# A change to a kernel

A Trainium2 kernel in Tile. Each change is traced through the code before it is run; then its result is given, and at the end why.

## The inputs

From the reference program:

~~~python
D_MODEL = 1024
BATCH = 1
SEQ = 256
DEPTH = 1
N_HEADS = 16
HEAD_DIM = 64
ATTN_WIDTH = N_HEADS * HEAD_DIM
KV_LATENT = 128
IDX_HEADS = 8
IDX_DIM = 64
TOPK_MAX = 256
Q_BLOCK = 128
RNN_WIDTH = 1024
RNN_BLOCKS = 16
RNN_BLOCK_DIM = RNN_WIDTH // RNN_BLOCKS
CONV_WIDTH = 4
LRU_C = 8.0
NORM_EPS = 1e-6
SPLITS = (ATTN_WIDTH, KV_LATENT, IDX_HEADS * IDX_DIM, IDX_DIM, IDX_HEADS, ATTN_WIDTH, RNN_WIDTH, RNN_WIDTH, 2 * D_MODEL)
IN_WIDTH = sum(SPLITS)
ROPE_THETA = 500000.0
MLA_HEADS = 8
MLA_NOPE = 64
MLA_ROPE = 32
MLA_V = 64
KV_LORA = 4 * MLA_V
Q_LORA = 3 * KV_LORA
ATTN_Q_BLOCK = 128
MOBA_HEADS = 8
MOBA_HD = 64
MOBA_ROT = MOBA_HD // 4
MOBA_BLOCK = 256
MOBA_TOPK = 3
MOBA_Q_CHUNK = 32
N_GROUPS = 4
EXPERTS_PER_GROUP = 8
N_EXPERTS = N_GROUPS * EXPERTS_PER_GROUP
EXPERT_TOPK = 2
EXPERT_FF = 256
EXPERT_BLOCK = 256
IN_WIDTH_2 = sum(IN_SPLITS)
_drawn_inputs = setup_inputs
def setup_inputs(seed=0):
    out = dict(first_inputs(seed))
    for name, value in second_inputs(seed + 1).items():
        if name != "x":
            out[name + "_2"] = value
    return out
def setup_inputs(seed=0):
    import zlib
    import numpy as np
    out = dict(_drawn_inputs(seed))
    spreads = {}
    factors = {'b_merge': 8.0,
     'kv_norm_gain': 8.0,
     'idx_ln_bias': 3.736,
     'conv_b': 2.815,
     'b_rg_a': 30.679,
     'b_rg_x': 8.0,
     'attn_norm_2': 7.525,
     'q_norm_2': 8.0,
     'kv_norm_2': 6.637,
     'b_router_group_2': 64.0,
     'final_norm_2': 21.599,
     'ffn_norm_2': 8.0,
     'b_router_expert_2': 21.76}
    for name, (base, spread) in spreads.items():
        noise = np.random.default_rng([zlib.crc32(name.encode()), seed]).standard_normal(out[name].shape)
        drawn = base * np.exp(spread * noise) if base else spread * noise
        out[name] = jnp.asarray(drawn.astype(out[name].dtype))
    for name, factor in factors.items():
        out[name] = (out[name] * factor).astype(out[name].dtype)
    return out
~~~

## The kernel

This version passes the check below. Parts that the changes do not touch are left out, as marked.

~~~python
from contextlib import ExitStack
import numpy as np
import concourse.bass as bass
import concourse.tile as tile
from concourse import mybir
from concourse._compat import with_exitstack
F32 = mybir.dt.float32
F32R = mybir.dt.float32r
I32 = mybir.dt.int32
AF = mybir.ActivationFunctionType
ALU = mybir.AluOpType
AX = mybir.AxisListType
PSUM = bass.MemoryType.PSUM
P = 128
T = 256
D = 1024
EPS = 1e-6
NEG = -1e30
TAKEN = -3e38
SLOT = 32
FILL = -2e38
NBIG, NHL, NMO, NS2, SPARE, POOLDIV = 19, 6, 4, 7, 1, 3
SLOPES = [2.0 ** (-0.5 * (h + 1)) for h in range(16)]
PIECES = [("A", 1600), ("qi0", 2048), ("qi1", 2048), ("xr0", 2048), ("rg", 1024)]
# ... lines 25 to 35 left out
DENSE = [n for n, _ in PIECES]
# ... lines 37 to 41 left out
QUARTERS = [(0, T), (T, T), (2 * T, T), (3 * T, T)]
LAST = [(0, T), (T, T), (2 * T, T), (3 * T, P), (3 * T + P, P)]
COLS = dict(PIECES)
OFFS = {}
# ... lines 46 to 49 left out
WTOTAL = _o
V_NORM, V_BM, V_CW, V_CB, V_BA, V_BX, V_FIN = 0, 8, 24, 56, 64, 72, 80
V_GF, V_GA2, V_QN, V_KN, V_FFN, V_HS = 88, 96, 104, 110, 112, 120
NV = 128
R_KV, R_LG, R_LB, R_RB = 0, 128, 192, 256
NR = 292
C_ID, C_TRI, C_IOTA = 0, 128, 256
NCA = 288
B_CM, B_DIST, B_RA, B_RB = 0, 256, 512, 640
NCB = 704
@with_exitstack
def tile_two_blocks(ctx: ExitStack, tc: tile.TileContext, w, xT_d, vecs_d, rows_d, consa_d, consb_d, wr_d, lam_d, out_d):
    nc = tc.nc
    cst = ctx.enter_context(tc.tile_pool(name="cst", bufs=1))
    s2p = ctx.enter_context(tc.tile_pool(name="s2p", bufs=NS2))
    tiny = ctx.enter_context(tc.tile_pool(name="tiny", bufs=4))
    bigp = ctx.enter_context(tc.tile_pool(name="bigp", bufs=NBIG))
    hl_stack, right_stack = ExitStack(), ExitStack()
    hlp = [hl_stack.enter_context(tc.tile_pool(name="hlp", bufs=4)), right_stack.enter_context(tc.tile_pool(name="hl2", bufs=2, side="right"))]
    dn = right_stack.enter_context(tc.tile_pool(name="dn", bufs=1, side="right"))
    psum_stack = ExitStack()
    psp = psum_stack.enter_context(tc.tile_pool(name="psp", bufs=2, space=PSUM))
    live = [0]
    def gone(n):
        live[0] -= n
    def big(name, dt=F32, cols=2048):
        live[0] += 1
        return slot(name, dt, cols)
    def slot(name, dt=F32, cols=2048):
        return bigp.tile([P, cols], dt, tag="big", name=name)
    def big3(name, dt=F32, m=8):
        return big(name, dt).rearrange("p (m t) -> p m t", m=m)
    def s2(name, dt=F32, cols=512):
        return s2p.tile([P, cols], dt, tag="s2", name=name)
    def tn(n, name, dt=F32):
        return tiny.tile([P, n], dt, tag=f"tn{n}", name=name)
    def mmp(name):
        return psp.tile([P, 512], F32, tag="mm", name=name, bufs=3)
    def pst(name):
        return psp.tile([P, 512], F32, tag="t", name=name)
    def pso(name="po"):
        return psp.tile([P, 512], F32, tag="o", name=name, bufs=1)
# ... lines 92 to 94 left out
    def load(n, t, c0=0, c1=None):
        c = COLS[n]
        c1 = c1 or c
        nc.sync.dma_start(t[:, c0:c1], w[OFFS[n]:OFFS[n] + P * c].rearrange("(p c) -> p c", p=P)[:, c0:c1])
    ring = []
    extra = []
    opened = []
    def more_slots(stack, name, n, side):
        stack.close()
        pool = ctx.enter_context(tc.tile_pool(name=name, bufs=n, side=side, reuse_waits="tile"))
        extra.extend([pool] * n)
        opened.extend([pool] * n)
    def alloc(name):
        i = emitted[0] - len(DENSE)
        if i < 0:
            return slot(name)
        if len(ring) < NBIG - 1 + NMO:
            ring.append(extra.pop() if extra else bigp)
        return ring[i % (NBIG - 1 + NMO)].tile([P, 2048], F32, tag="big", name=name)
    def ensure(upto):
        while emitted[0] <= upto:
            n = order[emitted[0]]
            raw[n] = alloc("w_" + n)
            if n == "dn7_3":
                load(n, raw[n], 0, 1024)
                load(n, raw[n], 1024, 2048)
            else:
                load(n, raw[n])
            emitted[0] += 1
    def piece(name):
        i = order.index(name)
        ensure(max(i + 1, min(i - 1 + NBIG - live[0] - SPARE + len(opened), len(DENSE) - 1 + NBIG - 1 + len(opened))))
        return raw[name]
    xT = big3("xT")
    vecs = cst.tile([P, NV], F32, name="vecs")
    consa = cst.tile([P, NCA], F32, name="consa")
    consb = dn.tile([P, NCB], F32, name="consb")
    rows = cst.tile([P, NR], F32, name="rows")
# ... lines 133 to 135 left out
    for i in range(4):
        nc.sync.dma_start(xT[:, 2 * i:2 * i + 2, :], xT_d[:, 2 * i:2 * i + 2, :])
        load("A", raw["A"], 400 * i, 400 * i + 400)
    ident = consa[:, C_ID:C_ID + P]
    tri = consa[:, C_TRI:C_TRI + P]
    iota = consa[:, C_IOTA:C_IOTA + 32]
    cm = consb[:, B_CM:B_CM + T]
    dist = consb[:, B_DIST:B_DIST + T]
    ones = cst.tile([P, P], F32, name="ones")
    nc.vector.memset(ones, 1.0)
    nc.scalar.activation(cst.tile([P, 1], F32, name="warm"), ones[:, 0:1], AF.Exp)
    ropeA = consb[:, B_RA:B_RA + 128].rearrange("p (b c) -> p b c", b=2)
    ropeB = consb[:, B_RB:B_RB + 64].rearrange("p (b c) -> p b c", b=2)
    def vec(base, m):
        return vecs[:, base + m:base + m + 1]
    def rsqrt(v, n, y=None):
        if y is None:
            y = tn(n, "rs_y")
        t = tn(n, "rs_t")
        vh = tn(n, "rs_v")
        nc.vector.tensor_scalar(y.bitcast(I32), v.bitcast(I32), -0.5, float(0x5F3759DF), ALU.mult, ALU.add)
        nc.vector.tensor_scalar(vh, v, -0.5, None, ALU.mult)
        for _ in range(3):
            for i in range(n):
                nc.vector.scalar_tensor_tensor(t[:, i:i + 1], y[:, i:i + 1], vh[:, i:i + 1], y[:, i:i + 1], ALU.mult, ALU.mult)
            nc.vector.scalar_tensor_tensor(y, t, 1.5, y, ALU.add, ALU.mult)
        return y
    todo = []
    def tick(n=1):
        for _ in range(n):
            if todo:
                for f in todo.pop(0):
                    f()
    nsplit = [0]
    def split(view, nk, width, eng=None):
        hl = (hlp[1] if len(hlp) > 1 and nsplit[0] % 3 == 0 else hlp[0]).tile([P, 1024], F32R, tag="hl", name="hl")
        n = nk * width
        h, l = (hl[:, o:o + n].rearrange("p (k c) -> p k c", k=nk) for o in (0, 512))
        nsplit[0] += 1
        e = eng or (nc.gpsimd if nsplit[0] % POOLDIV == 0 else nc.vector)
        nc.scalar.activation(h, view, AF.Copy)
        e.tensor_tensor(l, view, h.bitcast(F32), ALU.subtract)
        return h, l
    def mm3(out, ah, al, bh, bl, ks, first=True, last=True):
        n = 3 * len(ks)
        i = 0
        for k in ks:
            for l_, r_ in ((ah, bh), (ah, bl)):
                nc.tensor.matmul(out, l_(k), r_(k), start=first and i == 0, stop=last and i == n - 1)
                i += 1
        for k in ks:
            nc.tensor.matmul(out, al(k), bh(k), start=first and i == 0, stop=last and i == n - 1)
            i += 1
    def at(t, off=0):
        return lambda k: t[:, off + k, :]
    def dense_fm(ps, name, rh, rl, nk=8, width=T, c0=0, late=False):
        wv = piece(name)[:, :nk * width].rearrange("p (k c) -> p k c", k=nk)
        def part(j, q):
            c = c0 + j * P
            h, l = split(wv[:, 4 * q:4 * q + 4, c:c + P], 4, P)
            return ps[:, j * T:(j + 1) * T], (lambda k: h[:, k - 4 * q, :]), (lambda k: l[:, k - 4 * q, :]), rh, rl
        if late:
            for j in range(2):
                mm3(*part(j, 0), range(4), j == 0, False)
            tick()
            parts = [part(j, 1) for j in range(2)]
            for ks in ((4, 5), (6, 7)):
                for j in range(2):
                    mm3(*parts[j], ks, False, j == 1 and ks[0] == 6)
        else:
            nq = nk // 4
            for j in range(2):
# ... lines 208 to 211 left out
    def dense_tm(pss, name, ah, al, nk=8, width=T):
        wv = piece(name)[:, :nk * width].rearrange("p (k c) -> p k c", k=nk)
        n = min(512 // width, nk)
        one = pss[0] is pss[1]
        for q in range(0, nk, n):
            h, l = split(wv[:, q:q + n, :], n, width)
            for b in range(2):
                mm3(pss[b][:, (b * T if one else 0):][:, :width],
                    lambda k: ah[:, k, b * P:(b + 1) * P], lambda k: al[:, k, b * P:(b + 1) * P],
                    lambda k: h[:, k - q, :], lambda k: l[:, k - q, :], range(q, q + n),
                    q == 0 and (b == 0 or not one), q + n == nk and (b == 1 or not one))
            if q + n == nk // 2:
                tick()
    def bcast_s(col, tag, name):
        pt = pst("pb")
        dg = s2("dg")
        for b in range(2):
            nc.vector.tensor_scalar(dg[:, b * P:(b + 1) * P], ident, col[:, b:b + 1], None, ALU.mult)
            nc.tensor.matmul(pt[:, b * P:(b + 1) * P], ones, dg[:, b * P:(b + 1) * P], start=True, stop=True)
        t = dn.tile([P, T], F32, tag=tag, name=name)
        nc.vector.tensor_copy(t, pt[:, :T])
        return t
    def token_sums(groups):
        pt = pst("pts")
        for i, sqs in enumerate(groups):
            for b in range(2):
                for n, sq in enumerate(sqs):
                    nc.tensor.matmul(pt[:, 2 * i + b:2 * i + b + 1], sq[:, b * P:(b + 1) * P], ones[:, 0:1], start=n == 0, stop=n == len(sqs) - 1)
        return pt
    def bc2(t, m):
        return t.unsqueeze(1).to_broadcast([P, m, T])
    def v3(t, m=2):
        return t[:, :m * T].rearrange("p (m t) -> p m t", m=m)
    def split_out(dst_h, dst_l, src):
        nc.scalar.activation(dst_h, src, AF.Copy)
        nc.vector.tensor_tensor(dst_l, src, dst_h.bitcast(F32), ALU.subtract)
    BLK = ((0, P), (P, 3 * P))
    def attend(q_of, k_of, mask, scales, v_of, done):
        pr = []
        pT = []
        def logits():
            pss = [psp.tile([P, 512], F32, tag="s", name="ps_s") for _ in range(2)]
            for b, (c0, c1) in enumerate(BLK):
                for hd in range(2):
                    nc.tensor.matmul(pss[hd][:, c0:c1], q_of(hd, b), k_of(hd, c1 - c0), start=True, stop=True)
            for hd in range(2):
                ps = pss[hd]
                lg = s2("lg")
                mx = tn(2, "mx")
                sm = tn(2, "sm")
                for b, (c0, c1) in enumerate(BLK):
                    nc.vector.tensor_tensor_reduce(lg[:, c0:c1], ps[:, c0:c1], mask[b], -scales[hd], 3e38, ALU.add, ALU.min, mx[:, b:b + 1])
                    nc.scalar.activation(lg[:, c0:c1], lg[:, c0:c1], AF.Exp, bias=mx[:, b:b + 1], scale=-1.0, accum_out=sm[:, b:b + 1])
                nc.vector.reciprocal(sm, sm)
                for b, (c0, c1) in enumerate(BLK):
                    nc.vector.tensor_scalar(lg[:, c0:c1], lg[:, c0:c1], sm[:, b:b + 1], None, ALU.mult)
                pr.append(lg)
        def transposes():
            for hd in range(2):
                pt = pst("pt")
                for i in range(3):
                    nc.tensor.transpose(pt[:, i * P:(i + 1) * P], pr[hd][:, i * P:(i + 1) * P], ident)
                t = s2("pT")
                nc.scalar.activation(t[:, :3 * P], pt[:, :3 * P], AF.Copy)
                pT.append(t)
        def values():
            po = pso()
            for hd in range(2):
                o = po[64 * hd:64 * hd + 64, :]
                nc.tensor.matmul(o[:, 0:T], v_of(hd, 0), pT[hd][:, 0:T], start=True, stop=False)
                nc.tensor.matmul(o[:, P:T], v_of(hd, 1), pT[hd][:, T:3 * P], start=False, stop=True)
            done(po)
        return logits, transposes, values
    def pairs(units):
        st = [[units[0][0]]]
        for m, u in enumerate(units):
            st += [[units[m + 1][0]] if m + 1 < len(units) else [], [u[1]], [u[2]]]
        return [x for x in st if x]
    xh = big3("xh", F32R)
# ... lines 291 to 294 left out
    for q in range(4):
        for k in range(2 * q, 2 * q + 2):
            if k % 2:
                nc.vector.tensor_scalar(xh[:, k, :], xT[:, k, :], vec(V_NORM, k), None, ALU.mult)
            else:
                nc.scalar.activation(xh[:, k, :], xT[:, k, :], AF.Copy, scale=vec(V_NORM, k))
            nc.vector.scalar_tensor_tensor(xl[:, k, :], xT[:, k, :], vec(V_NORM, k), xh[:, k, :].bitcast(F32), ALU.mult, ALU.subtract)
        h, l = split(wA[:, 2 * q:2 * q + 2, :], 2, 200, nc.vector)
# ... lines 303 to 308 left out
        if q < 3:
            nc.gpsimd.tensor_tensor(v3(sqk), x2k, x2k, ALU.mult)
        else:
            nc.scalar.activation(v3(sqk), x2k, AF.Square)
        if q:
            nc.gpsimd.tensor_tensor(sqf[:, 0:512], sqf[:, 0:512], sqk, ALU.add)
# ... lines 315 to 327 left out
    s_tok = cst.tile([P, 2], F32, name="s_tok")
    w8 = cst.tile([P, 16], F32, name="w8")
    def input_scale():
        pt = token_sums([[sqf[:, 0:T], sqf[:, T:2 * T]]])
        v = tn(2, "v")
        nc.vector.tensor_scalar(v, pt[:, 0:2], 1.0 / D, EPS, ALU.mult, ALU.add)
        rsqrt(v, 2, s_tok)
        gone(1)
        return bcast_s(s_tok, "u1f", "s_bc")
    def latent_and_key():
# ... lines 338 to 344 left out
        for b in range(2):
            nc.vector.scalar_tensor_tensor(junk[:, :P], zt[:, b * T:b * T + P], 1.0 / KV, zt[:, b * T:b * T + P], ALU.mult, ALU.mult, accum_out=va[:, b:b + 1])
            nc.vector.bn_stats(st6[:, 6 * b:6 * b + 6], zt[:, b * T + P:b * T + 192])
            nc.vector.bn_aggr(mv[:, 2 * b:2 * b + 2], st6[:, 6 * b:6 * b + 6])
# ... lines 349 to 358 left out
    def ck_transpose():
        ptA = pst("ptA")
        for b in range(2):
            nc.tensor.transpose(ptA[:, b * P:(b + 1) * P], kdup[:, b, :], ident)
        for b in range(2):
            nc.tensor.transpose(ptA[:, T + b * P:T + (b + 1) * P], ctok[:, b, :], ident)
        nc.vector.tensor_copy(kT, ptA[:, 0:T])
        nc.vector.tensor_copy(cT, ptA[:, T:2 * T])
# ... lines 367 to 373 left out
    def index_scores(m):
        pss = [psp.tile([P, 512], F32, tag="s", name="ps_i") for _ in range(2)]
        for b, (c0, c1) in enumerate(BLK):
            for hd in range(2):
                r0 = 64 * hd
                nc.tensor.matmul(pss[hd][:, c0:c1], qi[r0:r0 + 64, m, b * P:(b + 1) * P], kT[r0:r0 + 64, 0:c1 - c0], start=True, stop=True)
        for hd in range(2):
            j = 2 * m + hd
            rl = s2("rl")
            nc.scalar.activation(rl[:, :3 * P], pss[hd][:, :3 * P], AF.Relu, scale=0.125)
            for b, (c0, c1) in enumerate(BLK):
                prev = (cm[:, P:T] if b == 0 else cm) if j == 0 else sc[:, c0:c1]
                nc.vector.scalar_tensor_tensor(sc[:, c0:c1], rl[:, c0:c1], w8[:, 8 * b + j:8 * b + j + 1], prev, ALU.mult, ALU.add)
    dm = dn.tile([P, 512], F32, tag="u2", name="dm")
    wk = s2("wk")
    def pick(r):
        for b, (c0, c1) in enumerate(BLK):
            src = sc if r == 0 else wk
            m8 = tn(8, "m8")
            nc.vector.max(m8, src[:, c0:c1])
            nc.vector.match_replace(wk[:, c0:c1], m8, src[:, c0:c1], TAKEN)
        if r == 7:
            nc.vector.tensor_scalar(wk[:, :3 * P], wk[:, :3 * P], -2e30, NEG, ALU.is_gt, ALU.mult)
            nc.vector.tensor_tensor(dm[:, 0:P], wk[:, 0:P], dist[:, P:T], ALU.add)
            nc.vector.tensor_tensor(dm[:, P:3 * P], wk[:, P:3 * P], dist, ALU.add)
    kv = {}
    def head_k(i):
        if i == 0:
            kv["k"] = big3("kTs")
        uu = raw["ukuv"]
        ps = pst("p_uk")
        for j in range(2):
            m = 2 * i + j
            nc.tensor.matmul(ps[:, j * T:(j + 1) * T], uu[:, m * P:(m + 1) * P], cT, start=True, stop=True)
        for j in range(2):
            m = 2 * i + j
            nc.scalar.activation(kv["k"][:, m, :], ps[:, j * T:(j + 1) * T], AF.Copy, scale=vec(V_HS, m))
    def head_v(i):
        if i == 0:
            kv["v"] = big3("vv", m=2)
        uu = raw["ukuv"]
        for b in range(2):
            ps = pst("p_uv")
            nc.tensor.matmul(ps, cT[:, b * P:(b + 1) * P], uu[:, 1024 + 512 * i:1536 + 512 * i], start=True, stop=True)
            nc.scalar.activation(kv["v"][:, b, 512 * i:512 * i + 512], ps, AF.Copy)
        gone(2 * i)
    hb = cst.tile([P, 32], F32, name="hb")
    sp4 = cst.tile([P, 8], F32, name="sp4")
    nsp4 = cst.tile([P, 8], F32, name="nsp4")
    nc.vector.tensor_scalar(hb[:, 0:16], vecs[:, V_BM:V_BM + 16], 0.5, None, ALU.mult)
    nc.vector.tensor_scalar(hb[:, 16:32], vecs[:, V_BA:V_BA + 16], 0.5, None, ALU.mult)
    lam = cst.tile([P, 8], F32, name="lam")
# ... lines 426 to 435 left out
    gfa = cst.tile([P, 8], F32, name="gfa")
    nc.vector.tensor_tensor(gfa, vecs[:, V_GF:V_GF + 8], vecs[:, V_GA2:V_GA2 + 8], ALU.mult)
    live[0] += 2
    wr = cst.tile([P, 8, 36], F32, name="wr")
# ... lines 440 to 448 left out
    def rnn_conv(m):
        xr = xrt[m // 2][:, m % 2, :]
        xc = xcs[m] = s2("xc")
        nc.scalar.activation(xc[:, :T], xr[:, 3:259], AF.Identity, bias=vec(V_CB, m), scale=vec(V_CW, 3 * 8 + m))
        for kk in range(3):
            nc.vector.scalar_tensor_tensor(xc[:, :T], xr[:, kk:kk + T], vec(V_CW, kk * 8 + m), xc[:, :T], ALU.mult, ALU.add)
    def rnn_gate(m):
        xc = xcs[m]
        pg = pst("pg")
        for g in range(2):
            for r0 in (0, 64):
                r = slice(r0, r0 + 64)
                nc.tensor.matmul(pg[r, g * T:(g + 1) * T], rgv[r, m, g, :], xc[r, :T], start=True, stop=True)
        rt = s2("rt")
        for g in range(2):
# ... lines 464 to 472 left out
    def rnn_scan(m):
        if m == 0:
            nc.scalar.activation(yy, yy, AF.Sqrt, scale=1.0 / 16)
        nc.gpsimd.tensor_tensor(yy3[:, m, :], yy3[:, m, :], ix[:, m, :], ALU.mult)
        nc.vector.tensor_tensor_scan(ix[:, m, :], la[:, m, :], yy3[:, m, :], 0.0, ALU.mult, ALU.add)
        gone(2 * (m // 7))
    def L(f, *a):
        return lambda: f(*a)
    todo += [[ck_transpose], [L(index_scores, 0)], [L(index_scores, 1)], [L(index_scores, 2)], [L(index_scores, 3), L(rnn_conv, 0)]]
    for m in range(8):
        st = [[L(pick, m)], [L(rnn_gate, m)]]
        if m < 7:
            st[0].append(L(rnn_conv, m + 1))
        if m < 4:
            st[1].append(L(head_k, m))
        elif m < 6:
            st[1].append(L(head_v, m - 4))
        todo += st
    for i in range(4):
        ps = mmp("p_xr")
        dense_fm(ps, f"xr{i}", xhk, xlk)
        xr = s2("xr", cols=520).rearrange("p (m t) -> p m t", m=2)
        nc.gpsimd.memset(xr[:, :, 0:3], 0.0)
        nc.vector.tensor_tensor(xr[:, :, 3:259], v3(ps), bc2(s_bc, 2), ALU.mult)
# ... lines 497 to 505 left out
    def attn1(m):
        def done(po):
            if m == 0:
                att["o"] = big3("oT")
            nc.scalar.activation(att["o"][:, m, :], po[:, :T], AF.Copy, scale=0.5)
            gone(3 * (m // 7))
        return attend(lambda hd, b: qT[64 * hd:64 * hd + 64, m, b * P:(b + 1) * P],
                      lambda hd, n: kv["k"][64 * hd:64 * hd + 64, m, 0:n],
                      (dm[:, 0:P], dm[:, P:3 * P]), SLOPES[2 * m:2 * m + 2],
                      lambda hd, b: kv["v"][:, b, 64 * (2 * m + hd):64 * (2 * m + hd) + 64], done)
    st = pairs([attn1(m) for m in range(8)])
    for m in range(8):
        st[m].append(L(rnn_scan, m))
    todo += st
    def merge_gate(nm, base, i, dst):
        ps = mmp("p_" + nm)
        dense_fm(ps, f"{nm}{i}", xhk, xlk)
        g = s2("g")
        nc.vector.tensor_tensor(v3(g), v3(ps), bc2(s_bc, 2), ALU.mult)
        for j in range(2):
            m = 2 * i + j
            nc.scalar.activation(dst[:, m, :], g[:, j * T:(j + 1) * T], AF.Tanh, bias=hb[:, base + m:base + m + 1], scale=0.5)
        tick()
    def gated(nm, i, other, dh, dl):
        ps = mmp("p_" + nm)
        dense_fm(ps, f"{nm}{i}", xhk, xlk)
        sl = slice(2 * i, 2 * i + 2)
        g = s2("g")
        t = s2("gt")
        nc.vector.tensor_tensor(v3(g), v3(ps), bc2(s_bc, 2), ALU.mult)
        nc.scalar.activation(t, g, AF.Tanh, scale=0.5)
        nc.gpsimd.tensor_tensor(v3(g), v3(g), other()[:, sl, :], ALU.mult)
        nc.vector.scalar_tensor_tensor(t, t, 1.0, g, ALU.add, ALU.mult)
        split_out(dh[:, sl, :], dl[:, sl, :], v3(t))
        tick()
    tmr = big3("tmr")
# ... lines 542 to 579 left out
    sq1 = dn.tile([P, 512], F32, tag="u2", name="sq1")
    for i in range(4):
        ps = mmp("p_wo")
        dense_fm(ps, f"wo{i}", at(mixh), at(mixl), late=i == 0)
        for j in range(2):
            m = 2 * i + j
            x1 = xT[:, m, :]
            nc.vector.scalar_tensor_tensor(x1, ps[:, j * T:(j + 1) * T], 0.5, x1, ALU.mult, ALU.add)
            nc.scalar.activation(hh[:, m, :], x1, AF.Copy, scale=gfa[:, m:m + 1])
            nc.vector.scalar_tensor_tensor(hl_[:, m, :], x1, gfa[:, m:m + 1], hh[:, m, :].bitcast(F32), ALU.mult, ALU.subtract)
        for j in range(2):
            m = 2 * i + j
            q = s2("q") if m else sq1
            nc.scalar.activation(q[:, 0:T], xT[:, m, :], AF.Square)
            nc.scalar.activation(q[:, T:2 * T], xT[:, m, :], AF.Square, scale=vec(V_GF, m))
            if m:
                nc.gpsimd.tensor_tensor(sq1, sq1, q[:, :512], ALU.add)
    gone(2)
    s1 = cst.tile([P, 2], F32, name="s1")
    s12 = cst.tile([P, 2], F32, name="s12")
    sbc = {}
    def block2_scale():
        pt = token_sums([[sq1[:, 0:T]], [sq1[:, T:2 * T]]])
        v = tn(2, "v")
        nc.vector.tensor_scalar(v, pt[:, 0:2], 1.0 / D, EPS, ALU.mult, ALU.add)
        rsqrt(v, 2, s1)
        v2 = tn(2, "v2")
        nc.vector.tensor_tensor(v2, s1, s1, ALU.mult)
        nc.vector.scalar_tensor_tensor(v2, v2, 1.0 / D, pt[:, 2:4], ALU.mult, ALU.mult)
        nc.vector.tensor_scalar(v2, v2, EPS, None, ALU.add)
        nc.vector.tensor_tensor(s12, rsqrt(v2, 2), s1, ALU.mult)
    def block2_bcast():
        sbc["12"] = bcast_s(s12, "u1f", "s12_bc")
        sbc["1"] = bcast_s(s1, "u1e", "s1_bc")
# ... lines 614 to 616 left out
    sq2 = dn.tile([P, 2, T], F32, tag="u2", name="sq2")
    for i in range(4):
        ps = mmp("p_cq")
        dense_fm(ps, f"cq{i}" if i < 3 else "ckv", hhk, hlk, late=i == 0)
        if i == 1:
            block2_scale()
        for j in range(2):
            m = 2 * i + j
            g = vec(V_QN, m)
            p_ = ps[:, j * T:(j + 1) * T]
            nc.scalar.activation(cqp[:, m, :], p_, AF.Copy, scale=g)
            nc.vector.scalar_tensor_tensor(cql[:, m, :], p_, g, cqp[:, m, :].bitcast(F32), ALU.mult, ALU.subtract)
        q = s2("q")
        nc.scalar.activation(q[:, :512], ps, AF.Square)
        if i in (0, 3):
            nc.gpsimd.tensor_tensor(sq2[:, i // 3, :], q[:, 0:T], q[:, T:2 * T], ALU.add)
        else:
            for j in range(2):
                nc.gpsimd.tensor_tensor(sq2[:, 0, :], sq2[:, 0, :], q[:, j * T:(j + 1) * T], ALU.add)
# ... lines 636 to 638 left out
    def put_o(which, m, po):
        if m == 0:
            obo[which] = big3("o" + which, F32R)
        split_out(obo[which][:, m, :], obo[which][:, 4 + m, :], po[:, :T])
        gone((3 if which == "a" else 2) * (m // 3))
    def rope_tm(X, H, rot, tab, eng=None):
        eng = eng or nc.vector
        half = rot // 2
        t = s2("rope")[:, :H * rot].rearrange("p (h r) -> p h r", h=H)
        bc = lambda a, n: a.unsqueeze(1).to_broadcast([P, H, n])
        eng.tensor_tensor(t[:, :, 0:half], X[:, :, half:rot], bc(tab[:, rot:rot + half], half), ALU.mult)
        eng.tensor_tensor(t[:, :, half:rot], X[:, :, 0:half], bc(tab[:, rot + half:2 * rot], half), ALU.mult)
        eng.tensor_tensor(X, X, bc(tab[:, 0:rot], rot), ALU.mult)
        eng.tensor_tensor(X, X, t, ALU.add)
    krt = dn.tile([P, 2, 32], F32, name="krt")
    sqk = cst.tile([P, 4], F32, name="sqk")
# ... lines 655 to 657 left out
    krf = dn.tile([32, T], F32, tag="u1g", name="krf")
    nc.scalar.activation(krf, ps[0:32, 0:T], AF.Copy)
    def key_rope():
        pt = pst("ptk")
        for b in range(2):
            nc.tensor.transpose(pt[:, 32 * b:32 * b + 32], krf[:, b * P:(b + 1) * P], ident[0:32, 0:32])
        for b in range(2):
            nc.vector.tensor_scalar(krt[:, b, :], pt[:, 32 * b:32 * b + 32], s12[:, b:b + 1], None, ALU.mult)
            rope_tm(krt[:, b, :].unsqueeze(1), 1, 32, ropeA[:, b, :])
    def latent_scales():
        s12q = tn(2, "s12q")
        nc.vector.tensor_tensor(s12q, s12, s12, ALU.mult)
        pt = token_sums([[sq2[:, 0, :]], [sq2[:, 1, :]]])
        vq = tn(4, "vq")
        for i, dim in ((0, 768), (1, 256)):
            nc.vector.scalar_tensor_tensor(vq[:, 2 * i:2 * i + 2], s12q, 1.0 / dim, pt[:, 2 * i:2 * i + 2], ALU.mult, ALU.mult)
        nc.vector.tensor_scalar(vq, vq, EPS, None, ALU.add)
        rq = rsqrt(vq, 4)
        for i in range(2):
            nc.vector.tensor_tensor(sqk[:, 2 * i:2 * i + 2], rq[:, 2 * i:2 * i + 2], s12, ALU.mult)
# ... lines 678 to 680 left out
    for i in range(3):
# ... lines 682 to 688 left out
        for b in range(2):
            nc.scalar.activation(qtm[:, b, i * T:(i + 1) * T], ps[:, b * T:(b + 1) * T], AF.Copy, scale=sqk[:, b:b + 1])
        tick()
    wv = piece("ukv").rearrange("p (k c) -> p k c", k=2)
    for i in range(2):
        hl2 = [split(wv[:, k:k + 1, 512 * i:512 * i + 512], 1, 512) for k in range(2)]
        for b in range(2):
# ... lines 696 to 698 left out
            p4 = ps.rearrange("p (h c) -> p h c", h=4)
            nc.scalar.activation(ktm[:, b, 4 * i:4 * i + 4, 0:64], p4[:, :, 0:64], AF.Copy, scale=sqk[:, 2 + b:3 + b])
            nc.scalar.activation(vm[:, b, 256 * i:256 * i + 256].rearrange("p (h c) -> p h c", h=4), p4[:, :, 64:128], AF.Copy, scale=sqk[:, 2 + b:3 + b])
        tick()
    gone(2)
    def mla_rope(b):
        rope_tm(qtm[:, b, :].rearrange("p (h c) -> p h c", c=96)[:, :, 64:96], 8, 32, ropeA[:, b, :])
        nc.gpsimd.tensor_copy(ktm[:, b, :, 64:96], krt[:, b, :].unsqueeze(1).to_broadcast([P, 8, 32]))
    mla = {}
    def mla_T(i):
        if i == 0:
            mla["q"] = big3("qTm")
            mla["k"] = big3("kTm")
        for src, dst in ((qtm, mla["q"]), (ktm.rearrange("p b h c -> p b (h c)"), mla["k"])):
            pt = pst("ptm")
            for j in range(2):
                for b in range(2):
                    c = (2 * i + j) * 96
                    nc.tensor.transpose(pt[0:96, j * T + b * P:j * T + (b + 1) * P], src[:, b, c:c + 96], ident)
            nc.vector.tensor_copy(dst[0:96, 2 * i:2 * i + 2, :], v3(pt)[0:96])
        gone(2 * (i // 3))
    def attn_mla(m):
        return attend(lambda hd, b: mla["q"][0:96, 2 * m + hd, b * P:(b + 1) * P],
                      lambda hd, n: mla["k"][0:96, 2 * m + hd, 0:n],
                      cmask, [96.0 ** -0.5] * 2,
                      lambda hd, b: vm[:, b, 64 * (2 * m + hd):64 * (2 * m + hd) + 64],
                      lambda po: put_o("a", m, po))
# ... lines 726 to 729 left out
    for m in range(1, 4):
        st[3 * m - 3].append(L(mla_T, m))
    todo += st
    qkt = big3("qkt", m=2)
    vb = big3("vb", m=2)
    for i in range(6):
        ps = mmp("p_qkv")
        dense_tm((ps, ps), f"{'qkv'[i // 2]}b{i % 2}", hh, hl_)
        for b in range(2):
            dst = qkt[:, b, i * T:(i + 1) * T] if i < 4 else vb[:, b, (i - 4) * T:(i - 3) * T]
            nc.scalar.activation(dst, ps[:, b * T:(b + 1) * T], AF.Copy, scale=s12[:, b:b + 1])
        tick()
    tok = {}
    def residual(i, b):
        if i == 0 and b == 0:
            tok["x2"] = big3("x2", m=2)
        if b == 0:
            for j in range(4):
                m = 4 * i + j
                nc.vector.scalar_tensor_tensor(xT[:, m, :], xT[:, m, :], vec(V_GF, m), sbc["1"], ALU.mult, ALU.mult)
        pt = pst("ptx")
        for j in range(4):
            nc.tensor.transpose(pt[:, j * P:(j + 1) * P], xT[:, 4 * i + j, b * P:(b + 1) * P], ident)
        nc.scalar.activation(tok["x2"][:, b, 512 * i:512 * i + 512], pt, AF.Copy)
        gone(i * b)
    def moba_rope(b):
        rope_tm(qkt[:, b, :].rearrange("p (h c) -> p h c", c=64)[:, :, 0:16], 16, 16, ropeB[:, b, :])
    def moba_T(i):
        if i == 0:
            kv["m"] = big3("qkT")
        pt = pst("ptq")
        for j in range(2):
            for b in range(2):
                c = (2 * i + j) * P
                nc.tensor.transpose(pt[:, j * T + b * P:j * T + (b + 1) * P], qkt[:, b, c:c + P], ident)
        nc.vector.tensor_copy(kv["m"][:, 2 * i:2 * i + 2, :], v3(pt))
        gone(i // 3)
    def attn_moba(m):
        return attend(lambda hd, b: kv["m"][64 * hd:64 * hd + 64, m, b * P:(b + 1) * P],
                      lambda hd, n: kv["m"][64 * hd:64 * hd + 64, 4 + m, 0:n],
                      cmask, [64.0 ** -0.5] * 2,
                      lambda hd, b: vb[:, b, 64 * (2 * m + hd):64 * (2 * m + hd) + 64],
                      lambda po: put_o("b", m, po))
# ... lines 773 to 777 left out
    def gate2(nm, i, dst):
        ps = mmp("p_" + nm)
        dense_fm(ps, f"{nm}{i}", hhk, hlk)
        g = s2("g")
        nc.vector.tensor_tensor(v3(g), v3(ps), bc2(sbc["12"], 2), ALU.mult)
        nc.scalar.activation(dst[:, 2 * i:2 * i + 2, :], v3(g), AF.Tanh, scale=0.5)
        tick()
    def out2(which, i, j):
        ps = mmp("p_o" + which)
        o = obo[which]
        dense_fm(ps, f"o{which}{i}", at(o), at(o, 4), 4, 512, T * j)
        return ps, slice(4 * i + 2 * j, 4 * i + 2 * j + 2)
    tga = big3("tga")
    for i in range(2):
# ... lines 792 to 802 left out
    tick(len(todo))
    x2 = tok["x2"]
    hlp.pop()
    more_slots(right_stack, "mo1", 2, "right")
    m2h = big3("m2h", F32R)
    m2l = big3("m2l", F32R)
    for i in range(2):
        for j in range(2):
            ps, m = out2("b", i, j)
            mt = s2("mt")
            nc.vector.scalar_tensor_tensor(v3(mt), tgb[:, m, :], 1.0, v3(ps), ALU.add, ALU.mult)
            (nc.vector if i * j else nc.gpsimd).tensor_tensor(v3(mt), v3(mt), tga[:, m, :], ALU.add)
            split_out(m2h[:, m, :], m2l[:, m, :], v3(mt))
    gone(3)
    def rtile(n, name, dt=F32):
        return cst.tile([P, 2, n], dt, name="r_" + name)
# ... lines 819 to 824 left out
    trir = cst.tile([P, 2, P], F32R, name="trir")
    nc.gpsimd.tensor_copy(trir[:, 0, :], tri)
    nc.gpsimd.tensor_copy(trir[:, 1, :], ones)
    ssx = cst.tile([P, 2, 4], F32, name="ssx")
    s3 = cst.tile([P, 2], F32, name="s3")
    pwarm = mmp("pwarm")
    def keep_warm(t, n):
        nc.tensor.matmul(pwarm[:, 0:T], ones, t.unsqueeze(1).to_broadcast([P, T // n, n]), start=True, stop=True)
    plg = [pso("plg"), psp.tile([P, 512], F32, tag="s", name="plg")]
    vpre = tn(2, "vpre")
    for i in range(4):
        last = i == 3
        pss = [mmp("p_w2"), psp.tile([P, 512], F32, tag="s", name="p_w2")] if last else [mmp("p_w2")] * 2
        dense_tm(pss, f"w2{i}", m2h, m2l)
        for b in range(2):
            xs = x2[:, b, i * T:(i + 1) * T]
            nc.vector.scalar_tensor_tensor(xs, pss[b][:, (0 if last else b * T):][:, :T], 0.5, xs, ALU.mult, ALU.add)
            j2 = s2("j2")
            nc.scalar.activation(j2[:, :T], xs, AF.Square, accum_out=ssx[:, b, i:i + 1])
            pt = pst("ptr")
            for j in range(2):
                k = 2 * i + j
                nc.tensor.transpose(pt[:, j * P:(j + 1) * P], x2[:, b, k * P:(k + 1) * P], ident)
            t = s2("x2T")
            nc.vector.tensor_copy(t[:, :T], pt[:, :T])
# ... lines 850 to 852 left out
            if last:
                vx = tn(1, "vx")
                nc.vector.scalar_tensor_tensor(vx, ssx[:, b, 3:4], 1.0 / D, vpre[:, b:b + 1], ALU.mult, ALU.add)
                keep_warm(x2[:, b, i * T:(i + 1) * T], T)
                rsqrt(vx, 1, s3[:, b:b + 1])
                nc.vector.scalar_tensor_tensor(lg[:, b, 0:36], plg[b][:, 0:36], s3[:, b:b + 1], rows[:, R_RB:R_RB + 36], ALU.mult, ALU.add)
# ... lines 859 to 884 left out
    pp = pst("p_pos")
    nc.tensor.matmul(pp[:, 0:32], trir[:, 0, :], Aa[:, 0, :], start=True, stop=True)
    nc.tensor.matmul(pp[:, 32:64], trir[:, 1, :], Aa[:, 0, :], start=True, stop=False)
    nc.tensor.matmul(pp[:, 32:64], trir[:, 0, :], Aa[:, 1, :], start=False, stop=True)
    pc = pst("p_cnt")
    nc.tensor.matmul(pc[:, 0:32], trir[:, 1, :], Aa[:, 0, :], start=True, stop=False)
    nc.tensor.matmul(pc[:, 0:32], trir[:, 1, :], Aa[:, 1, :], start=False, stop=True)
    far = rtile(32, "far")
    nc.vector.tensor_scalar(far, ex[:, :, 0:32], TAKEN, 4096.0, ALU.not_equal, ALU.mult)
# ... lines 894 to 911 left out
    nri = cst.tile([P, 1], I32, name="nri")
    def rounds():
        cmx = tn(1, "cmx")
        nc.vector.tensor_reduce(cmx, pc[:, 0:32], AX.X, ALU.max)
        thr = tn(8, "thr")
        nc.vector.tensor_scalar(thr[:, 0:7], iota[:, 1:8], float(SLOT), cmx, ALU.mult, ALU.is_lt)
        nrf = tn(1, "nrf")
        nc.vector.tensor_reduce(nrf, thr[:, 0:7], AX.X, ALU.add)
        nc.vector.tensor_copy(nri, nrf)
    gain2 = [vecs[:, V_FFN + 2 * i:V_FFN + 2 * i + 2].unsqueeze(2).to_broadcast([P, 2, P]) for i in range(4)]
    def one_hot(name, q):
        G = s2(name, cols=256).rearrange("p (b e s) -> p b e s", b=2, e=4)
        for b in range(2):
            sh = [P, 4, SLOT]
            nc.vector.tensor_tensor(G[:, b], pos[:, b, 4 * q:4 * q + 4].unsqueeze(2).to_broadcast(sh), iota.unsqueeze(1).to_broadcast(sh), ALU.is_equal)
        return G
    def gather(q, psm):
        G = one_hot("G", q).rearrange("p b e s -> p b (e s)")
        xg = [s2("xe").rearrange("p (k s) -> p k s", k=4) for _ in range(2)]
        def part(i):
            px = psm.tile([P, 512], F32, tag="m", name="px", bufs=3)
            for j in range(2):
                for b in range(2):
                    k = 2 * i + j
                    nc.tensor.matmul(px[:, j * P:(j + 1) * P], x2[:, b, k * P:(k + 1) * P], G[:, b], start=b == 0, stop=b == 1)
            nc.vector.tensor_tensor(xg[i // 2][:, i % 2 * 2:i % 2 * 2 + 2, :], px[:, :T].rearrange("p (k s) -> p k s", k=2), gain2[i], ALU.mult)
        def scales():
            pn = psm.tile([P, 512], F32, tag="m", name="pn", bufs=3)
            for b in range(2):
                nc.tensor.matmul(pn[:, 0:1], G[:, b], s3[:, b:b + 1], start=b == 0, stop=b == 1)
            ss = tn(2, "ss")
            nc.vector.tensor_scalar(ss[:, 0:1], pn[:, 0:1], 0.5, None, ALU.mult)
            nc.vector.tensor_tensor(ss[:, 1:2], ss[:, 0:1], ss[:, 0:1], ALU.mult)
            return ss
        return part, scales, xg
    def spread(q, psm, Ww):
        GW = one_hot("GW", q)
        for b in range(2):
            nc.vector.tensor_tensor(GW[:, b], GW[:, b], Ww[:, b, 4 * q:4 * q + 4].unsqueeze(2).to_broadcast([P, 4, SLOT]), ALU.mult)
        pw = psm.tile([P, 512], F32, tag="m", name="pw", bufs=3)
        for b in range(2):
            nc.tensor.transpose(pw[:, b * P:(b + 1) * P], GW[:, b].rearrange("p e s -> p (e s)"), ident)
        gwT = s2("gwT")
        nc.scalar.activation(gwT[:, :T], pw[:, :T], AF.Copy, scale=2.0)
        return gwT
    def products(q, get, psm, part, scales, xg, fresh):
        pgu = psm.tile([P, 512], F32, tag="g", name="pgu", bufs=1)
        ss = None if fresh else scales()
        for k in range(8):
            if fresh and k % 2 == 0:
                part(k // 2)
            wgu = get(f"gu{q}_{k}")
            for j in range(4):
                nc.tensor.matmul(pgu[32 * j:32 * j + 32, :], xg[k // 4][:, k % 4, 32 * j:32 * j + 32], wgu[:, 512 * j:512 * j + 512], start=k == 0, stop=k == 7, tile_position=(0, 32 * j))
        ss = ss or scales()
        th = s2("th")
        nc.scalar.activation(th[:, :T], pgu[:, :T], AF.Tanh, scale=ss[:, 0:1])
        nc.vector.scalar_tensor_tensor(th[:, :T], th[:, :T], 1.0, pgu[:, :T], ALU.add, ALU.mult)
        nc.vector.scalar_tensor_tensor(th[:, :T], th[:, :T], ss[:, 1:2], pgu[:, T:2 * T], ALU.mult, ALU.mult)
        return th
    def hidden(psm, th):
        ph = psm.tile([P, 512], F32, tag="m", name="ph", bufs=3)
        for i in range(2):
            nc.tensor.transpose(ph[:, i * P:(i + 1) * P], th[:, i * P:(i + 1) * P], ident)
        hT_ = s2("hT_")
        nc.vector.tensor_copy(hT_[:, :T], ph[:, :T])
        return hT_
    def outputs(q, get, psm, hT_, gwT, add):
        def down(c, n):
            py = psm.tile([P, 512], F32, tag="m", name="py", bufs=3)
            wd = get(f"dn{q}_{c // T}")
            o = 8 * (c % T)
            for kf in range(2):
                for j in range(4):
                    nc.tensor.matmul(py[32 * j:32 * j + 32, 0:n], hT_[:, kf * P + 32 * j:kf * P + 32 * j + 32], wd[:, o:o + n], start=kf == 0, stop=kf == 1, tile_position=(0, 32 * j))
                    o += n
            ys = s2("ys")
            nc.vector.tensor_copy(ys[:, :n], py[:, :n])
            return ys
        def sums(c, n, ys):
            for b in range(2):
                add(b, c, n, gwT[:, b * P:(b + 1) * P], ys[:, :n])
        if q == 7:
            for c, n in LAST:
                sums(c, n, down(c, n))
        else:
            ys = down(*QUARTERS[0])
            for i, (c, n) in enumerate(QUARTERS):
                nxt = down(*QUARTERS[i + 1]) if i < 3 else None
                sums(c, n, ys)
                ys = nxt
    def store(xg, ssf):
        vp = tn(2, "vp")
        sf = tn(2, "sf")
        nc.vector.tensor_reduce(vp, ssf[:, :, 0:4], AX.X, ALU.add)
        nc.vector.tensor_scalar(vp, vp, 1.0 / D, EPS, ALU.mult, ALU.add)
        for b in range(2):
            vf = tn(1, "vf")
            nc.vector.scalar_tensor_tensor(vf, ssf[:, b, 4:5], 1.0 / D, vp[:, b:b + 1], ALU.mult, ALU.add)
            rsqrt(vf, 1, sf[:, b:b + 1])
        for b in range(2):
            for i in range(2):
                sl = slice(512 * i, 512 * i + 512)
                if i:
                    nc.scalar.activation(xg[:, b, sl], xg[:, b, sl], AF.Copy, scale=sf[:, b:b + 1])
                else:
                    nc.vector.tensor_scalar(xg[:, b, sl], xg[:, b, sl], sf[:, b:b + 1], None, ALU.mult)
                (nc.scalar if i else nc.sync).dma_start(out_d[b * P:(b + 1) * P, sl], xg[:, b, sl])
    def add_to(pool, xo, b, c, n, lhsT, rhs):
        pa = pool.tile([P, 512], F32, tag="m", name="pa", bufs=3)
        nc.tensor.matmul(pa[:, :n], lhsT, rhs, start=True, stop=True)
        sl = slice(c, c + n)
        nc.vector.tensor_tensor(xo[:, b, sl], xo[:, b, sl], pa[:, :n], ALU.add)
    def finish(xo, xg, fin, ssf, b, c, n):
        sl = slice(c, c + n)
        j2 = s2("j2")
        i = [c for c, _ in LAST].index(c)
        nc.scalar.activation(j2[:, :n], xo[:, b, sl], AF.Square, accum_out=ssf[:, b, i:i + 1])
        nc.gpsimd.tensor_tensor(xg[:, b, sl], xo[:, b, sl], fin[:, sl], ALU.mult)
    def final_gain(psm):
        fin = big("fin")[:, 0:D]
        for i in range(2):
            dg = s2("dgf")
            pf = psm.tile([P, 512], F32, tag="m", name="pf", bufs=3)
            for j in range(4):
                sl = slice(j * P, (j + 1) * P)
                nc.vector.tensor_scalar(dg[:, sl], ident, vec(V_FIN, 4 * i + j), None, ALU.mult)
            nc.tensor.matmul(pf, ones, dg[:, 0:512], start=True, stop=True)
            nc.scalar.activation(fin[:, 512 * i:512 * i + 512], pf, AF.Copy)
        return fin
    ssf = cst.tile([P, 2, 5], F32, name="ssf")
    psum_stack.close()
    with tc.tile_pool(name="psm", bufs=1, space=PSUM) as psm:
        acc = []
        def add(q):
            def f(b, c, n, lhsT, rhs):
                nc.tensor.matmul(acc[0][:, b, c // 512, c % 512:c % 512 + n], lhsT, rhs, start=q == 0 and c % 512 == 0, stop=q == 6 and c % 512 == T)
            return f
        def add_last(b, c, n, lhsT, rhs):
            add_to(psm, xo, b, c, n, lhsT, rhs)
            finish(xo, xg, fin, ssf, b, c, n)
        def get(n):
            return raw[n]
        th = products(0, get, psm, *gather(0, psm), True)
        Ww = weights()
        rounds()
        gwT = spread(0, psm, Ww)
        acc.append(psm.tile([P, 2, 2, 512], F32, tag="acc", name="acc", bufs=1))
        for q in range(1, 8):
            part, scales, xe = gather(q, psm)
            for i in range(4):
                part(i)
            hT_ = hidden(psm, th)
            th = products(q, get, psm, part, scales, xe, False)
            nxt = spread(q, psm, Ww)
            if q == 5:
                fin = final_gain(psm)
            outputs(q - 1, get, psm, hT_, gwT, add(q - 1))
            gwT = nxt
        hT_ = hidden(psm, th)
        xo = big3("xo", m=2)
        xg = big3("xg", m=2)
        for b in range(2):
            for i in range(2):
                sl = slice(512 * i, 512 * i + 512)
                nc.vector.tensor_tensor(xo[:, b, sl], x2[:, b, sl], acc[0][:, b, i, :], ALU.add)
        outputs(7, get, psm, hT_, gwT, add_last)
        store(xg, ssf)
    nrv = nc.values_load(nri[0:1, 0:1], min_val=0, max_val=7)
    with tc.For_i(0, nrv, 1):
        with tc.tile_pool(name="psl", bufs=1, space=PSUM) as psl:
            nc.vector.tensor_scalar(pos, pos, -float(SLOT), None, ALU.add)
            for q in range(8):
                def get_again(n):
                    if n not in again:
                        again[n] = big("l_" + n)
                        load(n, again[n])
                    return again[n]
                def add_again(b, c, n, lhsT, rhs):
                    add_to(psl, xo, b, c, n, lhsT, rhs)
                    if q == 7:
                        finish(xo, xg, fin, ssf, b, c, n)
                again = {}
                th = products(q, get_again, psl, *gather(q, psl), True)
                outputs(q, get_again, psl, hidden(psl, th), spread(q, psl, Ww), add_again)
            store(xg, ssf)
KV = 128
def _kcols(a, k):
    return a.reshape(k, P, a.shape[1]).transpose(1, 0, 2)
def _constants():
    f = np.float32
    ca = np.zeros((P, NCA), f)
    p = np.arange(P)[:, None]
    ca[:, C_ID:C_ID + P] = np.eye(P)
    ca[:, C_TRI:C_TRI + P] = p < np.arange(P)[None, :]
    ca[:, C_IOTA:C_IOTA + 32] = np.arange(32)[None, :]
    j = np.arange(T)[None, :]
    d = j - p - P
    cb = np.zeros((P, NCB), f)
    cb[:, B_CM:B_CM + T] = np.where(d <= 0, 0.0, NEG)
    cb[:, B_DIST:B_DIST + T] = np.where(d <= 0, d, NEG)
    for rot, base in ((32, B_RA), (16, B_RB)):
        half = rot // 2
        inv = np.power(500000.0, -np.arange(half, dtype=np.float64) / half).astype(f)
        ang = (np.arange(T, dtype=f)[:, None] * inv[None, :]).astype(f).astype(np.float64)
        c, s = np.cos(ang).astype(f), np.sin(ang).astype(f)
        tab = np.concatenate([c, c, -s, s], axis=1).reshape(2, P, 2 * rot)
        cb[:, base:base + 4 * rot] = tab.transpose(1, 0, 2).reshape(P, 4 * rot)
    return ca, cb
def _pack(i):
    i = {k: np.asarray(v) for k, v in i.items()}
    f = np.float32
    win = _kcols(i["w_in"][0], 8)
    out = {}
    out["A"] = np.concatenate([win[:, :, 1024:1152], win[:, :, 1664:1736]], axis=2)
    def blocks(name, a, n, width=T):
        for j in range(n):
            out[f"{name}{j}"] = a[:, :, j * width:(j + 1) * width]
    blocks("qi", win[:, :, 1152:1664], 2)
    blocks("xr", win[:, :, 2760:3784], 4)
    blocks("q", win[:, :, 0:1024], 4)
    blocks("ga", win[:, :, 1736:2760], 4)
    blocks("gr", win[:, :, 3784:4808], 4)
    blocks("ma", win[:, :, 4808:5832], 4)
    blocks("mr", win[:, :, 5832:6856], 4)
    uk = i["w_uk"][0].transpose(1, 0, 2).reshape(P, 1024)
    uv = i["w_uv"][0].transpose(1, 0, 2).reshape(P, 1024)
    out["ukuv"] = np.concatenate([uk, uv], axis=1)
    rg = np.stack([i[nm][0].reshape(8, P, 64) for nm in ("w_rg_a", "w_rg_x")], axis=1)
    out["rg"] = rg.transpose(2, 0, 1, 3)
    blocks("rp", _kcols(i["w_rnn_proj"][0], 8), 4)
    blocks("ap", _kcols(i["w_attn_proj"][0], 8), 4)
    blocks("wo", _kcols(i["w_out"][0], 8), 4)
    w2 = _kcols(i["w_in_2"][0], 8)
    blocks("cq", w2[:, :, 0:768], 3)
    out["ckv"] = w2[:, :, 768:1024]
# ... lines 1148 to 1159 left out
    for q in range(8):
        for k in range(8):
            r = slice(k * P, (k + 1) * P)
            e = slice(4 * q, 4 * q + 4)
            out[f"gu{q}_{k}"] = np.concatenate([wg[e, r], wu[e, r]], axis=2).transpose(1, 0, 2)
        for h in range(4):
            s = 2 if q == 7 and h == 3 else 1
            a = wd[4 * q:4 * q + 4, :, h * T:(h + 1) * T].reshape(4, 2, P, s, T // s)
            out[f"dn{q}_{h}"] = a.transpose(2, 3, 1, 0, 4)
# ... lines 1169 to 1172 left out
    def put(base, a):
        a = a.reshape(-1, P).T
        vecs[:, base:base + a.shape[1]] = a
# ... lines 1176 to 1196 left out
def kernel(**inputs):
# ... lines 1198 to 1200 left out
    from concourse.bass_utils import run_bass_kernel_spmd as _run
    nc = _bacc.Bacc("TRN2", target_bir_lowering=False, num_devices=1)
    arrays, args = {}, []
    for name, a in _pack(inputs):
        a = np.ascontiguousarray(a)
        arrays[f"in_{name}_dram"] = a
        args.append(nc.dram_tensor(f"in_{name}_dram", a.shape, _mybir.dt.from_np(a.dtype), kind="ExternalInput").ap())
    args.append(nc.dram_tensor("out_0_dram", (T, D), _mybir.dt.float32, kind="ExternalOutput").ap())
    with _tile.TileContext(nc, schedule_with_timeline_sim=True) as tc:
        tile_two_blocks(tc, *args)
    r = _run(nc, [arrays], core_ids=[0])
    return r.results[0]["out_0_dram"].reshape(1, T, D)
~~~

## The check

Each version is built for the chip and then run in the instruction-level simulator with its race detector on. The run must end, and the outputs must be finite and agree with the reference within bounds. A version can fail by a data race, a semaphore race, a deadlock, NaN or inf, wrong values, a read of memory that it has not written, or a refusal by the build. The simulator fills memory that was never written with NaN and refuses most reads of bytes that still belong to an earlier tile. Tile gives a tile its slot at its first write; tiles of one tag take their slots in the order in which the code first writes them, while other ready work may be reordered; a deadlock over slots is found when the kernel is built. The race detector takes semaphore waits and drains, with what follows from them, as order. Queue order serves between TensorE's matmuls and transposes, except in the row-tile case below; on another engine it does not order a compute instruction's write after an earlier compute instruction's read, whatever the distance. It also counts as data races, when nothing orders them, two engines on one PSUM bank and 32-partition quadrant, reads included; two matmuls from different row tiles of one tiling mode into one bank and quadrant; and two Pool instructions in which different Q7 cores both read or both write the same 16 partitions, the cores being counted from each operand's start partition. A wait on an engine's compute instruction covers its earlier compute instructions. Most reads of SBUF or PSUM bytes last written under another tensor's name are refused, padding included.

## Change 1, to the kernel above

~~~diff
--- before.py
+++ after.py
@@ -991,15 +991,15 @@
         def sums(c, n, ys):
             for b in range(2):
                 add(b, c, n, gwT[:, b * P:(b + 1) * P], ys[:, :n])
-        if q == 7:
-            for c, n in LAST:
-                sums(c, n, down(c, n))
-        else:
-            ys = down(*QUARTERS[0])
-            for i, (c, n) in enumerate(QUARTERS):
-                nxt = down(*QUARTERS[i + 1]) if i < 3 else None
-                sums(c, n, ys)
-                ys = nxt
+        cols = LAST if q == 7 else QUARTERS
+        ys = []
+        for i, (c, n) in enumerate(cols):
+            ys.append(down(c, n))
+            if i and (q < 7 or i < 4):
+                sums(*cols[i - 1], ys[i - 1])
+            if q == 7 and i == 3:
+                sums(c, n, ys[i])
+        sums(*cols[-1], ys[-1])
     def store(xg, ssf):
         vp = tn(2, "vp")
         sf = tn(2, "sf")
@@ -1017,16 +1017,19 @@
                 else:
                     nc.vector.tensor_scalar(xg[:, b, sl], xg[:, b, sl], sf[:, b:b + 1], None, ALU.mult)
                 (nc.scalar if i else nc.sync).dma_start(out_d[b * P:(b + 1) * P, sl], xg[:, b, sl])
-    def add_to(pool, xo, b, c, n, lhsT, rhs):
+    def add_to(pool, xo, b, c, n, lhsT, rhs, prev=None):
         pa = pool.tile([P, 512], F32, tag="m", name="pa", bufs=3)
         nc.tensor.matmul(pa[:, :n], lhsT, rhs, start=True, stop=True)
         sl = slice(c, c + n)
-        nc.vector.tensor_tensor(xo[:, b, sl], xo[:, b, sl], pa[:, :n], ALU.add)
+        nc.vector.tensor_tensor(xo[:, b, sl], xo[:, b, sl] if prev is None else prev, pa[:, :n], ALU.add)
     def finish(xo, xg, fin, ssf, b, c, n):
         sl = slice(c, c + n)
         j2 = s2("j2")
         i = [c for c, _ in LAST].index(c)
-        nc.scalar.activation(j2[:, :n], xo[:, b, sl], AF.Square, accum_out=ssf[:, b, i:i + 1])
+        if i == 4 and b:
+            nc.vector.scalar_tensor_tensor(j2[:, :n], xo[:, b, sl], 1.0, xo[:, b, sl], ALU.mult, ALU.mult, accum_out=ssf[:, b, i:i + 1])
+        else:
+            nc.scalar.activation(j2[:, :n], xo[:, b, sl], AF.Square, accum_out=ssf[:, b, i:i + 1])
         nc.gpsimd.tensor_tensor(xg[:, b, sl], xo[:, b, sl], fin[:, sl], ALU.mult)
     def final_gain(psm):
         fin = big("fin")[:, 0:D]
@@ -1045,10 +1048,10 @@
         acc = []
         def add(q):
             def f(b, c, n, lhsT, rhs):
-                nc.tensor.matmul(acc[0][:, b, c // 512, c % 512:c % 512 + n], lhsT, rhs, start=q == 0 and c % 512 == 0, stop=q == 6 and c % 512 == T)
+                nc.tensor.matmul(acc[0][:, b, c // 512, c % 512:c % 512 + n], lhsT, rhs, start=False, stop=q == 6 and c % 512 == T)
             return f
         def add_last(b, c, n, lhsT, rhs):
-            add_to(psm, xo, b, c, n, lhsT, rhs)
+            add_to(psm, xo, b, c, n, lhsT, rhs, acc[0][:, b, c // 512, c % 512:c % 512 + n])
             finish(xo, xg, fin, ssf, b, c, n)
         def get(n):
             return raw[n]
@@ -1057,6 +1060,9 @@
         rounds()
         gwT = spread(0, psm, Ww)
         acc.append(psm.tile([P, 2, 2, 512], F32, tag="acc", name="acc", bufs=1))
+        for b in range(2):
+            for i in range(2):
+                nc.tensor.matmul(acc[0][:, b, i, :], ident, x2[:, b, 512 * i:512 * i + 512], start=True, stop=False)
         for q in range(1, 8):
             part, scales, xe = gather(q, psm)
             for i in range(4):
@@ -1071,10 +1077,6 @@
         hT_ = hidden(psm, th)
         xo = big3("xo", m=2)
         xg = big3("xg", m=2)
-        for b in range(2):
-            for i in range(2):
-                sl = slice(512 * i, 512 * i + 512)
-                nc.vector.tensor_tensor(xo[:, b, sl], x2[:, b, sl], acc[0][:, b, i, :], ALU.add)
         outputs(7, get, psm, hT_, gwT, add_last)
         store(xg, ssf)
     nrv = nc.values_load(nri[0:1, 0:1], min_val=0, max_val=7)
~~~

### Trace

1. The diff, hunk by hunk.
- `outputs`: one loop over `cols` replaces two branches; it reorders `down` and `sums`. Touches PSUM tag "m" (`py`, `pa`, bufs=3) and tag "s2" (`ys`, `j2`, 7 slots).
- `add_to`: optional `prev` replaces `xo` as the first input of the VectorE add.
- `finish`: for `i == 4`, `b == 1` the sum of squares moves to VectorE, into `ssf[:, 1, 4:5]`.
- `add`: `start=False` on every matmul into `acc`.
- `add_last`: passes a slice of `acc[0]` as `prev`.
- New: four identity matmuls seed `acc[0][:, b, i, :]` from `x2`, `start=True`.
- Removed: four VectorE adds `xo = x2 + acc`.

2. Is every chunk summed once in `outputs`? For q < 7, `cols` has 4 entries. i=0: down0. i=1: down1, sums0. i=2: down2, sums1. i=3: down3, sums2. After the loop: sums3. This is the old order exactly. For q = 7, 5 entries. i=0: down0. i=1: down1, sums0. i=2: down2, sums1. i=3: down3, sums2, then sums3 by `if q == 7 and i == 3`. i=4: down4, and `i < 4` is false, so no sums. After the loop: `sums(*cols[-1], ys[-1])` with (896, 128). Five chunks, each once, each with its own `ys`.

3. Slot pressure at q = 7. A `py` is read only by the `tensor_copy` into `ys` that follows it, and a `pa` only by the add that follows it, so no "m" tile waits on a later "m" tile. In "s2", `hT_`, `gwT` and at most two `ys` are held, plus `j2` tiles, whose readers do not exist and which free after their write. That is five to six of `NS2 = 7`. In the `For_i` body `xg` of `gather` and `th` have their last readers in `products` and `hidden`, before `outputs`. `get_again` loads `dn7_1` one step earlier; it is a "big" tile whose predecessors `gu7_k` are already consumed by `products`. No cycle forms.

4. The seed matmuls. `acc` is [P, 2, 2, 512] fp32: 8 KiB a partition, four banks, and `acc[0][:, b, i, :]` is 512 fp32, one whole bank. `ident` is [128, 128] fp32 as lhsT, `x2[:, b, 512*i:512*i+512]` is [128, 512] fp32; output is `ident.T @ x2 = x2`, tokens on partitions, the same layout as the removed add used. The bank count is unchanged: "m" 3, "g" 1, "acc" 4, total 8. `x2` was last written in the `w2` loop, before this point. The Trainium skill, page "PSUM — Partial Sum Buffer", states that a `first_mm` matmul clears the written bits of its bank on the quadrants it writes and sets them on the columns it writes, and names an identity matmul with `first_mm` as the way to seed a non-zero value. Each seed covers its entire bank on all 128 partitions, so all bits end up set.

5. The accumulating matmuls. q=0, c=0: `acc[0][:, b, 0, 0:256]`, adds onto the seed. c=256: columns 256:512 of bank i=0; formerly an overwrite on cleared bits, now an add on set bits, onto the seed, as intended. c=512 and 768 do the same in i=1. q=6, c=256 and c=768 carry `stop`. The other `start=True` matmuls in between go to "m" and "g" tiles, other banks. TensorE matmuls run in program order and all use full rows, so the seed precedes the adds. After q=6 `acc` holds `x2` plus groups 0 to 6, the value that `xo` used to receive.

6. First write of `xo`. With the adds removed, `add_last` is its first writer: `tensor_tensor(xo[:, b, sl], prev, pa[:, :n], ALU.add)`. With `prev` given, `xo` is not read. The slices of `acc` are: c=0 gives [0, 0:256], c=256 gives [0, 256:512], c=512 gives [1, 0:256], c=768 gives [1, 256:384], c=896 gives [1, 384:512]. Columns 0 to 1024 of both `b` are written before `finish` reads them, and `add_again` later finds `xo` complete. `xo` is still written before `xg` in code order, since `finish` follows `add_to`. The removed block also carried VectorE's wait for the last `acc` matmul; Tile regenerates it for the new reader. No unwritten read arises.

7. Are the operands of that add legal? The first input is `prev`, a slice of `acc[0]`, allocated by `psm.tile([P, 2, 2, 512], F32, tag="acc", ...)` in a pool with `space=PSUM`. The second is `pa[:, :n]`, from `pool.tile([P, 512], F32, tag="m", name="pa", bufs=3)` with `pool = psm`. Both tensor inputs lie in PSUM. The old forms had one each: `xo` with `pa`, and `x2` with `acc`. The Trainium skill, page "PSUM — Partial Sum Buffer", states that a VectorE instruction may take at most one tensor input from PSUM, and that with two the chip reads the second as zeros with no error; only pointer scalars and the match pairs are exempt. `pa` is a [128, 256] or [128, 128] tensor input, not a pointer scalar. All ten adds of `add_last` (5 chunks, 2 blocks) break this rule, starting with b=0, c=0.

8. How does that fail? The operand pair is one that the hardware rules forbid, and it is visible statically from the two access patterns when the instruction is emitted, so it falls under a refusal at build. If the instruction were let through and executed as the chip does, `xo` would equal `acc` plus zero: the output of experts 28 to 31 would be missing for the tokens in the first 32 slots of each, giving finite wrong values. Which stage catches it the Trainium skill does not say; the violation itself is certain on every schedule.

9. The change in `finish`. `scalar_tensor_tensor(j2, xo, 1.0, xo, mult, mult, accum_out=ssf[:, 1, 4:5])` computes `(xo * 1.0) * xo`, the square, and its sum over 128 columns. Both inputs are SBUF and start at partition 0, so the quadrant hang condition does not apply. Its VectorE neighbours are the add that writes `xo[:, 1, 896:1024]` before it and the `tensor_reduce` and `vf` ops of `store` after it; these are read-after-write pairs on tracked tiles, for which Tile emits the semaphores. `store` reads `ssf[:, b, 4:5]`, the bytes written here. This hunk is sound.

10. Weighing. The reordering, the seed, the `start=False` flags and the VectorE square all close. The single fault is `tensor_tensor(xo, acc slice, pa)` with two PSUM inputs. An illegal operand pair is met at build, before any simulation, so a refusal ranks first; wrong values rank second, should the builder accept it; a pass would need a simulator that reads both inputs normally. The forecast is a refusal by the build.

Verdict before the run: the build refuses it (chance of passing: 7 in 100).

### Result

The version was refused by the build.

~~~text
AssertionError: tensor_tensor: in0 and in1 cannot both be in PSUM; an instruction reads at most one non-scalar input from PSUM (copy one to SBUF first)
  line 999, in outputs: sums(*cols[i - 1], ys[i - 1])
  line 993, in sums: add(b, c, n, gwT[:, b * P:(b + 1) * P], ys[:, :n])
  line 1054, in add_last: add_to(psm, xo, b, c, n, lhsT, rhs, acc[0][:, b, c // 512, c % 512:c % 512 + n])
  line 1024, in add_to: nc.vector.tensor_tensor(xo[:, b, sl], xo[:, b, sl] if prev is None else prev, pa[:, :n], ALU.add)
~~~

## Trying a fix

Step 7 found it: `add_to` gives `tensor_tensor` the slice of `acc[0]` as in0 and `pa[:, :n]` as in1, both in PSUM, and the first call from `add_last` is refused. A repair can bring one to SBUF; copying the `acc` slice into `xo` depends on no group 7 product.

~~~diff
--- before.py
+++ after.py
@@ -1022,5 +1022,7 @@
         nc.tensor.matmul(pa[:, :n], lhsT, rhs, start=True, stop=True)
         sl = slice(c, c + n)
-        nc.vector.tensor_tensor(xo[:, b, sl], xo[:, b, sl] if prev is None else prev, pa[:, :n], ALU.add)
+        if prev is not None:
+            nc.scalar.activation(xo[:, b, sl], prev, AF.Copy)
+        nc.vector.tensor_tensor(xo[:, b, sl], xo[:, b, sl], pa[:, :n], ALU.add)
     def finish(xo, xg, fin, ssf, b, c, n):
         sl = slice(c, c + n)
~~~

Each add now reads `xo` from SBUF and only `pa` from PSUM. The ScalarE copy fills the same slice of `xo` first, so nothing unwritten is read, and Tile orders it after the matmuls into `acc` and before the add. No tile or bank is added, and `xo` is still written before `xg`. What remains is the risk that the seed matmuls, the reordered `outputs` or the VectorE square hold a fault that the build refusal hid; this looks small. Chance of passing: 85 in 100.

The patched version passed the check.

The run confirms that a ScalarE copy of the `acc` slice into `xo` before each add satisfies the build and leaves the values within bounds; the patched version was not run on a chip. The patch removes the fault itself: no add in `add_last` has two tensor inputs from PSUM. Ten slice copies on ScalarE take the place of the four removed adds. Only `add_last` passes `prev`, so no other call needs mending. The reordering and the VectorE square passed only together with the rest.

## Why change 1 failed

A VectorE instruction takes at most one tensor input from PSUM; the Trainium skill, page "PSUM — Partial Sum Buffer", states it, and the builder asserts it.

Before the change every add kept to it: `add_to` paired `xo` in SBUF with `pa`, and the removed adds paired `x2` in SBUF with `acc`. Those removed adds were also what moved the sum from PSUM into `xo`.

On a chip. The build refuses this version, so no program exists and nothing reaches a chip.

The trace in hindsight. Step 7 decided it: it traced both inputs to the same PSUM pool and named the first offending add. One clause of step 9 is false, without bearing on the result: the `tensor_reduce` of `store` reads `ssf[:, :, 0:4]`, not the `ssf[:, 1, 4:5]` written by the VectorE square, so in `store` only the `vf` op of b=1 forms a read-after-write pair with it. The message settles the doubt of step 8: the builder asserts on the operand pair when the instruction is emitted. The patched version keeps the reordered `outputs`, the identity seeds, `start=False` and the VectorE square, and it passed; this bears out the conclusions of steps 2 to 5 and step 9's verdict on its hunk in the simulator. In the patched version the ScalarE copy takes the place that step 6 gives to the add, as the first writer of `xo`. The trace named no second fault, and the run of the patched version showed none.

To carry over. When a change replaces a tensor input of a VectorE instruction, for example to skip an evacuation, follow every tensor input back to its pool: at most one may lie in PSUM. Pointer scalars do not count.
